# A change to a kernel

A Trainium2 kernel in Tile. Each change is traced through the code before it is run; then its result is given, and at the end why.

## The inputs

From the reference program:

~~~python
D_MODEL = 1024
BATCH = 1
SEQ = 1024
DEPTH = 1
HEAD_DIM = 64
RWKV_HEADS = 8
RWKV_WIDTH = RWKV_HEADS * HEAD_DIM
ATT_HEADS = 8
ATT_WIDTH = ATT_HEADS * HEAD_DIM
IDX_HEADS = 8
IDX_DIM = 64
DECAY_RANK = 64
AAA_RANK = 64
GATE_RANK = 128
MAX_TOPK = 256
Q_BLOCK = 128
ROPE_THETA = 10000.0
D_FF = ((8 * D_MODEL // 3 + 255) // 256) * 256
NORM_EPS = 1e-6
LNX_EPS = 64e-5
RWKV_COLS = 3 * RWKV_WIDTH + DECAY_RANK + AAA_RANK + GATE_RANK
ATT_COLS = 3 * ATT_WIDTH
IDX_COLS = IDX_HEADS * IDX_DIM + IDX_DIM + IDX_HEADS
GATE_COLS = 2 * D_MODEL
IN_COLS = RWKV_COLS + ATT_COLS + IDX_COLS + GATE_COLS
kernel_name = "hybrid_rwkv7_dsa_gated_block"
_drawn_inputs = setup_inputs
def setup_inputs(seed: int = 0) -> dict:
    key = jax.random.key(seed)
    ks = jax.random.split(key, 24)
    nrm = lambda k, shape, s: jax.random.normal(k, shape, jnp.float32) * s
    return {
        "x": jax.random.normal(ks[0], (BATCH, SEQ, D_MODEL), jnp.float32),
        "norm1_g": 1.0 + nrm(ks[1], (D_MODEL,), 0.05),
        "w_in": nrm(ks[2], (D_MODEL, IN_COLS), D_MODEL ** -0.5),
        "tshift_mu": jax.random.uniform(ks[3], (RWKV_COLS,), jnp.float32),
        "w_decay_up": nrm(ks[4], (DECAY_RANK, RWKV_WIDTH), 0.5 * DECAY_RANK ** -0.5),
        "w0": nrm(ks[5], (RWKV_WIDTH,), 0.5),
        "a_up": nrm(ks[6], (AAA_RANK, RWKV_WIDTH), 0.5 * AAA_RANK ** -0.5),
        "a0": nrm(ks[7], (RWKV_WIDTH,), 0.5),
        "g_up": nrm(ks[8], (GATE_RANK, RWKV_WIDTH), GATE_RANK ** -0.5),
        "k_k": 0.85 + nrm(ks[9], (RWKV_WIDTH,), 0.05),
        "k_a": 1.0 + nrm(ks[10], (RWKV_WIDTH,), 0.05),
        "r_k": nrm(ks[11], (RWKV_HEADS, HEAD_DIM), 0.1),
        "lnx_g": 1.0 + nrm(ks[12], (RWKV_WIDTH,), 0.05),
        "lnx_b": nrm(ks[13], (RWKV_WIDTH,), 0.01),
        "w_o_rwkv": nrm(ks[14], (RWKV_WIDTH, D_MODEL), RWKV_WIDTH ** -0.5),
        "w_o_att": nrm(ks[15], (ATT_WIDTH, D_MODEL), ATT_WIDTH ** -0.5),
        "w_out": nrm(ks[16], (D_MODEL, D_MODEL), D_MODEL ** -0.5),
        "norm2_g": 1.0 + nrm(ks[17], (D_MODEL,), 0.05),
        "w_ffn_in": nrm(ks[18], (D_MODEL, 2 * D_FF), D_MODEL ** -0.5),
        "w_ffn_out": nrm(ks[19], (D_FF, D_MODEL), D_FF ** -0.5),
        "normf_g": 1.0 + nrm(ks[20], (D_MODEL,), 0.05),
    }
def setup_inputs(seed=0):
    import zlib
    import numpy as np
    out = dict(_drawn_inputs(seed))
    spreads = {}
    factors = {'w_decay_up': 2.862, 'k_k': 50.771, 'k_a': 2.728, 'lnx_g': 3.531, 'lnx_b': 25.071}
    for name, (base, spread) in spreads.items():
        noise = np.random.default_rng([zlib.crc32(name.encode()), seed]).standard_normal(out[name].shape)
        drawn = base * np.exp(spread * noise) if base else spread * noise
        out[name] = __import__('jax').numpy.asarray(drawn.astype(out[name].dtype))
    for name, factor in factors.items():
        out[name] = (out[name] * factor).astype(out[name].dtype)
    return out
~~~

## The kernel

This version passes the check below. Parts that the changes do not touch are left out, as marked.

~~~python
import math
from collections import deque
from contextlib import ExitStack
import numpy as np
import concourse.bass as bass
import concourse.tile as tile
from concourse import mybir
from concourse._compat import with_exitstack
F32 = mybir.dt.float32
F32R = mybir.dt.float32r
BF16 = mybir.dt.bfloat16
U32 = mybir.dt.uint32
AF = mybir.ActivationFunctionType
ALU = mybir.AluOpType
AX = mybir.AxisListType
D = 1024
S = 1024
HT = 512
NFF = 22
GROUPS = [(0, 8), (8, 8), (16, 6)]
TOPK = 256
C1 = math.exp(-0.5)
NEG = -3.0e38
BIG = 1.0e30
CT_R, CT_K, CT_V, CT_WA, CT_GD = 0, 4, 8, 12, 13
CT_Q, CT_AK, CT_AV = 14, 18, 22
CT_IQ, CT_IK = 26, 30
CT_GA, CT_GB = 31, 39
NCT = 47
P_N1, P_N2, P_NF, P_MU, P_W0, P_A0, P_KK, P_KA, P_LG, P_LB, P_RK = 0, 8, 16, 24, 38, 42, 46, 50, 54, 58, 62
NPAR = 66
K_ID, K_ONE, K_CAUS, K_BO = range(4)
@with_exitstack
def block_kernel(ctx: ExitStack, tc: tile.TileContext, ins: dict, outT: bass.AP, stop=None, dbg=None):
    nc = tc.nc
    V, A, G, T, SY = nc.vector, nc.scalar, nc.gpsimd, nc.tensor, nc.sync
    cp = ctx.enter_context(tc.tile_pool(name="cp", bufs=1))
    wp = ctx.enter_context(tc.tile_pool(name="wp", bufs=2))
    tp = ctx.enter_context(tc.tile_pool(name="tp", bufs=4))
    dp = ctx.enter_context(tc.tile_pool(name="dp", bufs=1, space=bass.MemoryType.DRAM))
    psA = ctx.enter_context(tc.tile_pool(name="psA", bufs=3, space=bass.MemoryType.PSUM))
    psM = ctx.enter_context(tc.tile_pool(name="psM", bufs=5, space=bass.MemoryType.PSUM))
    kc = cp.tile([128, 2, 128], F32, name="kc")
    SY.dma_start(kc, ins["consts"][:, 0:2, :])
    ident, ones = kc[:, K_ID, :], kc[:, K_ONE, :]
    par = cp.tile([128, NPAR], F32, name="par")
    SY.dma_start(par, ins["params"])
    omu = cp.tile([128, 14], F32, name="omu")
    V.tensor_scalar(omu, par[:, P_MU:P_MU + 14], -1.0, 1.0, op0=ALU.mult, op1=ALU.add)
    hb = cp.tile([128, 16], F32, name="hb")
# ... lines 51 to 53 left out
    mhalf = cp.tile([128, 16], F32, name="mhalf")
    V.memset(mhalf, -0.5)
    widx = cp.tile([128, 8, 8], F32, name="widx")
    halo = cp.tile([128, 14], F32, name="halo")
    def scratch(name, shape):
        return [dp.tile(shape, F32, name=f"{name}{h}") for h in range(2)]
    d_rw = {ct: dp.tile([n, 128, S], F32, name=f"d_rw{ct}")
# ... lines 61 to 66 left out
    d_g = scratch("d_g", [16, 128, HT])
    d_h = scratch("d_h", [8, 128, HT])
    d_ya = scratch("d_ya", [4, 128, HT])
    d_yb = scratch("d_yb", [4, 128, HT])
    d_n = [dp.tile([64, 32, 32], F32, name=f"d_n{q}") for q in range(4)]
    d_w = [dp.tile([64, 32, 32], F32, name=f"d_w{q}") for q in range(4)]
    def acc():
        return psA.tile([128, HT], F32, tag="acc", name="acc")
    def mix():
        return psM.tile([128, HT], F32, tag="mix", name="mix")
    def tmp():
        return tp.tile([128, HT], F32, tag="tmp", name="tmp")
    def split(hi, lo, x):
        A.activation(hi, x, AF.Copy)
        V.tensor_tensor(lo, x, hi.bitcast(F32), op=ALU.subtract)
    def weights(src, nk=8):
        with tc.high_priority():
            st = wp.tile([128, nk, 128], F32, tag="wst", name="wst", bufs=3)
            SY.dma_start(st, src)
            hi = wp.tile([128, nk, 128], F32R, tag="whi", name="whi")
            lo = wp.tile([128, nk, 128], F32R, tag="wlo", name="wlo")
            split(hi, lo, st)
        return hi, lo
    def mm3(ps, w, act, nk=8, wk=0, ak=0, tok=None):
        whi, wlo = w
        ahi, alo = act
        tok = slice(0, HT) if tok is None else tok
        for k in range(nk):
            T.matmul(ps, whi[:, wk + k, :], ahi[:, ak + k, tok], start=k == 0, stop=False)
            T.matmul(ps, whi[:, wk + k, :], alo[:, ak + k, tok], start=False, stop=False)
            if k % 2:
                yield 4
        for k in range(nk):
            T.matmul(ps, wlo[:, wk + k, :], ahi[:, ak + k, tok], start=False, stop=k == nk - 1)
            if k % 4 == 3 or k == nk - 1:
                yield k % 4 + 1
    fill = deque()
    credit = [0]
    def pump(n):
        credit[0] += n
        while credit[0] > 0 and fill:
            try:
                credit[0] -= next(fill[0])
            except StopIteration:
                fill.popleft()
        if not fill:
            credit[0] = 0
    def run(*gens):
        for g in gens:
            for _ in g:
                pass
    def blend(a, b, n, m):
        a, b = iter(a), iter(b)
        while a is not None or b is not None:
            for _ in range(n):
                if a is not None:
                    y = next(a, None)
                    if y is None:
                        a = None
                    else:
                        yield y
            for _ in range(m):
                if b is not None:
                    y = next(b, None)
                    if y is None:
                        b = None
                    else:
                        yield y
    def act_tiles(pool, tag, tags=None):
        hi, lo = ((tags or (f"{tag}hi", f"{tag}lo"))[i] for i in range(2))
        return (pool.tile([128, 8, HT], F32R, tag=hi, name=f"{tag}hi"),
                pool.tile([128, 8, HT], F32R, tag=lo, name=f"{tag}lo"))
    def opened(side, name, **kw):
        stack = ExitStack()
        return stack, stack.enter_context(tc.tile_pool(name=name, bufs=1, side=side, reuse_waits="tile", **kw))
    class Sumsq:
        def __init__(self, h):
            self.h = h
            self.acc = tp.tile([128, HT], F32, tag="sacc", name="sacc", bufs=1)
        def add(self, k):
            if k == 0:
                A.activation(self.acc, self.h[:, 0, :], AF.Square)
            else:
                sq = tmp()
                A.activation(sq, self.h[:, k, :], AF.Square)
                V.tensor_tensor(self.acc, self.acc, sq, op=ALU.add)
        def apply(self, gcol, emit):
            h = self.h
            yield -10
            ss = mix()
            for t in range(4):
                T.matmul(ss[:, 2 * t:2 * t + 2], self.acc[:, t * 128:(t + 1) * 128], ones[:, 0:2],
                         start=True, stop=True)
            rs = tp.tile([128, 8], F32, tag="rs", name="rs", bufs=1)
            V.tensor_scalar(rs, ss[:, 0:8], 1.0 / D, 1e-6, op0=ALU.mult, op1=ALU.add)
            rs2 = tp.tile([128, 8], F32, tag="rs2", name="rs2", bufs=1)
            G.tensor_tensor(rs2, rs, mhalf[:, 0:8], op=ALU.pow)
            dg = tmp()
            for t in range(4):
                V.tensor_scalar(dg[:, t * 128:(t + 1) * 128], ident, rs2[:, 2 * t:2 * t + 1], None, op0=ALU.mult)
            yield -18
            rb = mix()
            for t in range(4):
                T.matmul(rb[:, t * 128:(t + 1) * 128], ones, dg[:, t * 128:(t + 1) * 128], start=True, stop=True)
            for k in range(8):
                u = tmp()
                V.scalar_tensor_tensor(u, h[:, k, :], par[:, gcol + k:gcol + k + 1], rb, op0=ALU.mult, op1=ALU.mult)
                emit(k, u)
            yield -16
        def split(self, gcol, tiles):
            hi, lo = tiles
            return self.apply(gcol, lambda k, u: split(hi[:, k, :], lo[:, k, :], u))
    def load_x(half, pool, tag):
        h = pool.tile([128, 8, HT], F32, tag=tag, name="h")
        src = ins["xT"][:, half * HT:(half + 1) * HT].rearrange("(k p) t -> p k t", p=128)
        for j in range(8):
            SY.dma_start(h[:, j, :], src[:, j, :])
        return h
    def norm1(half, pool, u):
        sq = Sumsq(load_x(half, pool, f"h{half}"))
        for k in range(8):
            sq.add(k)
        run(sq.split(P_N1, u))
    def proj(ct, us, out, off=0, between=None):
        w = weights(ins["w_in"][ct])
        for half, u in enumerate(us):
            if half == 1 and between:
                between()
            ps = acc()
            o = off if half == 0 else 0
            yield from mm3(ps[:, :HT - o], w, u, tok=slice(o, HT))
            out(half, ps)
    def stage(pool, dt=F32):
        return pool.tile([128, 2, HT], dt, tag="stg", name="stg", bufs=2)
    def proj_rwkv(us, pj):
        for g0, n in ((CT_WA, 1), (CT_GD, 1), (CT_K, 4), (CT_R, 4), (CT_V, 4)):
            for j in range(n):
                ct = g0 + j
                st = stage(pj)
                mu = par[:, P_MU + ct:P_MU + ct + 1]
                pss = []
                def out(half, ps):
                    s = st[:, half, :]
                    A.activation(s, ps, AF.Copy, scale=omu[:, ct:ct + 1])
                    V.scalar_tensor_tensor(s[:, 1:], ps[:, :HT - 1], mu, s[:, 1:], op0=ALU.mult, op1=ALU.add)
                    if half == 0:
                        A.activation(halo[:, ct:ct + 1], ps[:, HT - 1:HT], AF.Copy)
                    else:
                        V.scalar_tensor_tensor(s[:, 0:1], halo[:, ct:ct + 1], mu, s[:, 0:1],
                                               op0=ALU.mult, op1=ALU.add)
                yield from proj(ct, us, out)
                SY.dma_start(d_rw[g0][j], st.rearrange("p h t -> p (h t)"))
    def rope(cs, ps, half, off=0, scale=1.0, rows=128):
        n = HT - off
        t0 = half * HT + off
        dst, s = tmp(), tmp()
        for j in range(rows // 32):
            A.activation(s[32 * j:32 * j + 32, :n], ps[32 * (j ^ 1):32 * (j ^ 1) + 32, :n], AF.Copy, scale=scale)
        r = slice(0, rows)
        V.scalar_tensor_tensor(dst[r, :n], ps[r, :n], scale, cs[r, 0, t0:t0 + n], op0=ALU.mult, op1=ALU.mult)
        V.tensor_tensor(s[r, :n], s[r, :n], cs[r, 1, t0:t0 + n], op=ALU.mult)
        V.tensor_tensor(dst[r, :n], dst[r, :n], s[r, :n], op=ALU.add)
        return dst
    def stack(st, x, n):
        for e in range(2):
            a, b = slice(64 * e, 64 * e + 64), slice(64 - 64 * e, 128 - 64 * e)
            A.activation(st[a, e, :n], x[a, :n], AF.Copy)
            V.tensor_tensor(st[b, e, :n], x[a, :n], st[a, e, :n].bitcast(F32), op=ALU.subtract)
    def proj_idx(us, pj, cp2, cs, between):
        raws = []
        def out_k(half, ps):
            raw = cp2.tile([128, HT], F32, tag=f"raw{half}", name="raw")
            A.activation(raw, ps, AF.Copy)
            raws.append(raw)
            ik = rope(cs, ps, half, rows=64)
            kst = stage(pj, F32R)
            split(kst[0:64, 0, :], kst[0:64, 1, :], ik[0:64, :])
            SY.dma_start(d_ik[half].rearrange("c p t -> p c t"), kst[0:64, :, :].bitcast(F32))
        yield from proj(CT_IK, us, out_k, between=between)
        off = 256
        for j in range(4):
            def out_q(half, ps):
                o = off if half == 0 else 0
                st = stage(pj, F32R)
                stack(st, rope(cs, ps, half, o), HT - o)
                SY.dma_start(d_iq[half][2 * j:2 * j + 2, :, o:].rearrange("h p t -> p h t"),
                             st[:, :, :HT - o].bitcast(F32))
            yield from proj(CT_IQ + j, us, out_q, off=off)
        for half in range(2):
            pt = mix()
# ... lines 257 to 261 left out
            yield 4
    def proj_qkv(us, pj, cs):
        for j in range(4):
            def out_k(half, ps):
                kst = stage(pj, F32R)
                split(kst[:, 0, :], kst[:, 1, :], rope(cs, ps, half))
                SY.dma_start(d_k[half][j:j + 5:4].rearrange("c p t -> p c t"), kst.bitcast(F32))
            yield from proj(CT_AK + j, us, out_k)
        for j in range(4):
            def out_q(half, ps):
                st = stage(pj, F32R)
                stack(st, rope(cs, ps, half, scale=0.125), HT)
                SY.dma_start(d_q[half][2 * j:2 * j + 2].rearrange("h p t -> p h t"), st.bitcast(F32))
            yield from proj(CT_Q + j, us, out_q)
        def flip(raw, half, j):
            pt = mix()
            for t in range(4):
                T.transpose(pt[:, t * 128:(t + 1) * 128], raw[:, t * 128:(t + 1) * 128], ident)
            st = stage(pj)
            A.activation(st[:, 0, :], pt, AF.Copy)
            SY.dma_start(d_v[half][:, :, j * 128:(j + 1) * 128].rearrange("t p c -> p t c"),
                         st[:, 0, :].rearrange("p (t c) -> p t c", t=4))
        prev = []
        for j in range(4):
            def out_v(half, ps):
                if prev:
                    flip(*prev.pop())
                raw = tmp()
                A.activation(raw, ps, AF.Copy)
                prev.append((raw, half, j))
            yield from proj(CT_AV + j, us, out_v)
        yield -6
        flip(*prev.pop())
        yield 4
    def proj_gates(half, u):
        for g in range(16):
            def out(_, ps):
                t = tmp()
                A.activation(t, ps, AF.Tanh, scale=0.5)
                SY.dma_start(d_g[half][g], t)
            yield from proj(CT_GA + g, [u], out)
    state = cp.tile([128, 4, 64], F32, tag="S", name="S", bufs=2)
    V.memset(state, 0.0)
    sref = [state]
    def rwkv_consts(p):
        blk = p.tile([128, 128], F32, name="blk")
        SY.dma_start(blk, ins["consts"][:, K_BO, :])
        cmask = p.tile([128, 192], F32, name="cmask")
        SY.dma_start(cmask, ins["cmask"])
        wup = p.tile([128, 512], F32, name="wup")
        SY.dma_start(wup, ins["wa_up"])
        gup = p.tile([128, 512], F32, name="gup")
        SY.dma_start(gup, ins["g_up"])
        rmask = p.tile([128, 256], F32, name="rmask")
        SY.dma_start(rmask, ins["rmask"])
        ind2 = p.tile([128, 2], F32, name="ind2")
        SY.dma_start(ind2, ins["ind2"])
        ind8 = p.tile([8, 512], F32, name="ind8")
        SY.dma_start(ind8, ins["ind8"])
        return blk, cmask, wup, gup, rmask, ind2, ind8
    def rwkv(half, p, consts):
        blk, cmask, wup, gup, rmask, ind2, ind8 = consts
        def t4(tag, shape=(128, 4, 256)):
            return p.tile(list(shape), F32, tag=tag, name=tag)
        for q in range(2 * half, 2 * half + 2):
            c0 = q % 2 * 256
            def load(tag, ct, n):
                t = p.tile([128, n, 256], F32, tag=tag, name=tag)
                SY.dma_start(t, d_rw[ct][:, :, q * 256:(q + 1) * 256].rearrange("c p t -> p c t"))
                return t
# ... lines 332 to 335 left out
            v = load("v", CT_V, 4)
            pump(16)
            th = wa[0:64, :]
            A.activation(th, wa[0:64, :], AF.Tanh)
            L = t4("x1")
            for c in range(2):
                ps = mix()
                for e in range(2):
# ... lines 344 to 346 left out
                    A.activation(L[:, ct, :], ps[:, e * 256:(e + 1) * 256], AF.Tanh, scale=0.5,
                                 bias=hb[:, ct:ct + 1])
            ta = t4("x2")
            for c in range(2):
                ps = mix()
                for e in range(2):
# ... lines 353 to 355 left out
                    A.activation(ta[:, ct, :], ps[:, e * 256:(e + 1) * 256], AF.Tanh, scale=0.5,
                                 bias=hb[:, 4 + ct:5 + ct])
            sg = gd
            A.activation(sg, gd, AF.Tanh, scale=0.5)
# ... lines 360 to 363 left out
            P = p.tile([128, 4, 4, 65], F32, tag="P", name="P")
# ... lines 365 to 369 left out
            PC = p.tile([128, 4, 4], F32, tag="PC", name="PC")
# ... lines 371 to 380 left out
            UV = [p.tile([128, 2, 512], F32, tag=f"UV{i}", name="UV") for i in range(2)]
# ... lines 382 to 392 left out
            nr = p.tile([128, 16], F32, tag="nr", name="nr")
            V.tensor_scalar(nr, ps[:, 0:16], 1e-24, None, op0=ALU.max)
            nr2 = p.tile([128, 16], F32, tag="nr2", name="nr2")
            G.tensor_tensor(nr2, nr, mhalf, op=ALU.pow)
            pump(26)
            ps = mix()
            for t in range(2):
                T.transpose(ps[0:8, t * 128:(t + 1) * 128], nr2[:, t * 8:(t + 1) * 8], ident)
            nrT = p.tile([8, 256], F32, tag="nrT", name="nrT")
            A.activation(nrT, ps[0:8, 0:256], AF.Copy)
            pump(6)
            for c in range(2):
                ps = mix()
# ... lines 406 to 411 left out
            AR = p.tile([128, 4, 4, 2, 64], F32, tag="AR", name="AR")
# ... lines 413 to 419 left out
            BK = [p.tile([128, 2, 2, 4, 64], F32, tag=f"BK{c}", name="BK") for c in range(2)]
# ... lines 421 to 432 left out
            bon = v
            pump(40)
            for c in range(2):
                ps = mix()
                for e in range(2):
                    ct = 2 * c + e
                    T.matmul(ps[:, e * 256:(e + 1) * 256], blk, rk[:, ct, :], start=True, stop=True)
                V.tensor_tensor(bon[:, 2 * c:2 * c + 2, :], v[:, 2 * c:2 * c + 2, :],
                                ps.rearrange("p (c t) -> p c t", c=2), op=ALU.mult)
            MT = []
            for c in range(4):
                pr, pa = divmod(c, 2)
                m = p.tile([128, 8, 128], F32, tag=f"x{c}", name="MT")
                pss = [mix(), mix()]
                for hh in range(4):
                    for g in range(2):
                        h = 2 * hh + g
                        ct, ro = h // 2, slice((h % 2) * 64, (h % 2) * 64 + 64)
                        T.matmul(pss[g][:, hh * 128:(hh + 1) * 128],
                                 BK[ct // 2][ro, ct % 2, pr, 2 * pa:2 * pa + 2, :].rearrange("p s t -> p (s t)"),
                                 AR[ro, ct, c, :, :].rearrange("p s t -> p (s t)"), start=True, stop=True)
                for g in range(2):
                    V.tensor_tensor(m[:, g::2, :], pss[g].rearrange("p (h t) -> p h t", h=4),
                                    cmask[:, 64 - 64 * pa:192 - 64 * pa].unsqueeze(1).to_broadcast([128, 4, 128]),
                                    op=ALU.mult)
                MT.append(m)
                ba = 64 - 64 * pa
                for b in range(2):
                    i0 = (c * 2 + b) * 8
                    SY.dma_start(d_n[q][i0:i0 + 8].rearrange("h s t -> s h t"),
                                 m[ba + 32 * b:ba + 32 * b + 32, :, ba + 32 * b:ba + 32 * b + 32])
            NAT = []
            for pr in range(2):
                n = p.tile([128, 2, 512], F32, tag=f"x{4 + pr}", name="NAT")
                for pa in range(2):
                    ps = mix()
                    for ct in range(4):
                        T.transpose(ps[:, ct * 128:(ct + 1) * 128],
                                    BK[ct // 2][:, ct % 2, pr, 2 * pa:2 * pa + 2, :].rearrange("p s t -> p (s t)"),
                                    ident)
                    A.activation(n[:, pa, :], ps, AF.Copy)
                NAT.append(n)
            pump(150)
            N = p.tile([64, 32, 32], F32, tag="x6", name="N")
            SY.dma_start(N, d_n[q])
            W = p.tile([64, 32, 32], F32, tag="x7", name="W")
            V.tensor_scalar(W, N, -1.0, None, op0=ALU.mult)
            V.memset(W.rearrange("p a b -> p (a b)")[:, 0:1024:33], 1.0)
            tw = p.tile([64, 256], F32, tag="tw", name="tw")
            for l in range(1, 31):
                m = 31 - l
                o = tw[:, 0:l * m].rearrange("p (a b) -> p a b", a=l)
                V.tensor_tensor(o, W[:, 0:l, l:l + 1].to_broadcast([64, l, m]),
                                N[:, l:l + 1, l + 1:32].to_broadcast([64, l, m]), op=ALU.mult)
                V.tensor_tensor(W[:, 0:l, l + 1:32], W[:, 0:l, l + 1:32], o, op=ALU.subtract)
            SY.dma_start(d_w[q], W)
            TT = p.tile([128, 2, 8, 64], F32, tag="BK0", name="TT")
            TZ = p.tile([128, 2, 2, 8, 32], F32, tag="BK1", name="TZ")
            for pa in range(2):
                ba = 64 - 64 * pa
                V.memset(TT[ba + 32:ba + 64, :, :, 0:32], 0.0)
                for pr in range(2):
                    for b in range(2):
                        i0 = ((pr * 2 + pa) * 2 + b) * 8
                        SY.dma_start(TT[ba + 32 * b:ba + 32 * b + 32, pr, :, 32 * b:32 * b + 32],
                                     d_w[q][i0:i0 + 8].rearrange("h j i -> j h i"))
                    V.transpose(TZ[ba:ba + 32, 0, pr, :, :], TT[ba:ba + 32, pr, :, 0:32])
            both = [(h, pa, 64 - 64 * pa, 64 * pa) for h in range(8) for pa in range(2)]
            hd = [(h, h // 2, slice((h % 2) * 64, (h % 2) * 64 + 64), slice(h * 64, h * 64 + 64)) for h in range(8)]
            for pr in range(2):
                ps = mix()
                for h, pa, ba, kb in both:
                    T.matmul(ps[ba + 32:ba + 64, h * 32:(h + 1) * 32], MT[2 * pr + pa][ba:ba + 32, h, ba + 32:ba + 64],
                             TZ[ba:ba + 32, 0, pr, h, :], start=True, stop=True)
                for ba in (64, 0):
                    A.activation(TZ[ba + 32:ba + 64, 1, pr, :, :],
                                 ps[ba + 32:ba + 64, 0:256].rearrange("p (h t) -> p h t", h=8), AF.Copy)
            def inner(pr):
                ps = mix()
                for h, pa, ba, kb in both:
                    hc = hd[h][3]
                    T.matmul(ps[ba:ba + 64, hc], MT[2 * pr + pa][kb:kb + 64, h, ba:ba + 64],
                             UV[pr][kb:kb + 64, pa, hc], start=True, stop=True)
                rhs = p.tile([128, 512], F32, tag="rhs", name="rhs")
                A.activation(rhs, ps, AF.Copy)
                return rhs
            rhs = inner(0)
            pump(4)
            for pr in range(2):
                ps = mix()
# ... lines 523 to 528 left out
            def finish(pr, yc, y2):
# ... lines 530 to 536 left out
                for ct in range(4):
                    A.activation(yT[:, ct, :], pt[:, ct * 128:(ct + 1) * 128], AF.Identity,
                                 scale=par[:, P_LG + ct:P_LG + ct + 1], bias=par[:, P_LB + ct:P_LB + ct + 1])
                V.tensor_tensor(yT, yT, bon[:, :, pr * 128:(pr + 1) * 128], op=ALU.add)
                V.tensor_tensor(yT, yT, pg.rearrange("p (c t) -> p c t", c=4), op=ALU.mult)
                SY.dma_start(d_ya[half][:, :, c0 + pr * 128:c0 + (pr + 1) * 128].rearrange("c p t -> p c t"), yT)
            late = None
            for pr in range(2):
                yb = p.tile([128, 2, 512], F32, tag=("P", "x6")[pr], name="yb")
                yc, y2 = yb[:, 0, :], yb[:, 1, :]
                for pa in range(2):
# ... lines 548 to 555 left out
                    for g in range(2):
# ... lines 557 to 559 left out
                        A.activation(y2.rearrange("p (c g t) -> p c g t", c=4, g=2)[kb:kb + 64, :, g, :],
                                     a4[kb:kb + 64], AF.Copy)
                    pump(6)
                    ps = mix()
                    for h, ct, ro, hc in hd:
# ... lines 565 to 570 left out
                    else:
                        pump(6)
                    ps = mix()
                    for h, ct, ro, hc in hd:
                        T.matmul(ps[ro, ct * 64:ct * 64 + 64], NAT[pr][:, pa, hc], UV[pr][:, pa, hc],
                                 start=True, stop=True)
                    new = cp.tile([128, 4, 64], F32, tag="S", name="S", bufs=2)
# ... lines 578 to 580 left out
                    if pa == 0:
                        pump(7)
                py = mix()
                for h, pa, ba, kb in both:
# ... lines 585 to 589 left out
                mn = p.tile([128, 8], F32, tag="mn", name="mn", bufs=2)
# ... lines 591 to 596 left out
                vr = p.tile([128, 8], F32, tag="vr", name="vr", bufs=2)
                V.tensor_reduce(vr, y2.rearrange("p (h t) -> p h t", h=8), axis=AX.X, op=ALU.add)
                V.tensor_scalar(vr, vr, 1.0 / 64, 64e-5, op0=ALU.mult, op1=ALU.add)
                rs = p.tile([128, 8], F32, tag="yrs", name="yrs", bufs=2)
                G.tensor_tensor(rs, vr, mhalf[:, 0:8], op=ALU.pow)
                V.tensor_tensor(yh, yh, rs.unsqueeze(2).to_broadcast([128, 8, 64]), op=ALU.mult)
                late = pr, yc, y2
            pump(40)
            finish(*late)
    def pieces(n):
        m = -(-n // 512)
        return [(i * (n // m), n // m) for i in range(m)]
    blocks_of = [range(4 * h, 4 * h + 4) for h in range(2)]
    def masks(bp):
        caus = bp.tile([128, 128], F32, name="caus")
        SY.dma_start(caus, ins["consts"][:, K_CAUS, :])
        bias = {}
        for b in range(8):
            bias[b] = bp.tile([128, (b + 1) * 128], BF16, name=f"bias{b}")
            if b < 2:
                V.memset(bias[b], 0.0)
                V.tensor_scalar(bias[b][:, b * 128:], caus, BIG / 3.0e38, None, op0=ALU.mult)
        return caus, bias
    def scores(p, caus):
        ik = p.tile([128, 2, S], F32R, name="ik")
        for h in range(2):
            for e in range(2):
                SY.dma_start(ik[64 * e:64 * e + 64, :, h * HT:(h + 1) * HT].bitcast(F32),
                             d_ik[h].rearrange("c p t -> p c t"))
        sc = {}
        for b in range(2, 8):
            n = (b + 1) * 128
            iq = p.tile([128, 8, 128], F32R, tag="iq", name="iq", bufs=2)
            o = (b % 4) * 128
            SY.dma_start(iq.bitcast(F32), d_iq[b // 4][:, :, o:o + 128].rearrange("h p t -> p h t"))
            s = p.tile([128, n], F32, tag=f"sc{b}", name="sc")
            for c, w in pieces(n):
                for h in range(8):
                    ps = mix()
                    for i in range(2):
                        T.matmul(ps[:, :w], iq[:, h, :], ik[:, i, c:c + w], start=i == 0, stop=i == 1)
                    rl = p.tile([128, 512], F32, tag="rl", name="rl", bufs=3)
                    A.activation(rl[:, :w], ps[:, :w], AF.Relu)
                    if h == 0:
                        V.tensor_scalar(s[:, c:c + w], rl[:, :w], widx[:, b, 0:1], 0.0, op0=ALU.mult, op1=ALU.add)
                    else:
                        V.scalar_tensor_tensor(s[:, c:c + w], rl[:, :w], widx[:, b, h:h + 1], s[:, c:c + w],
                                               op0=ALU.mult, op1=ALU.add)
                    pump(2)
            V.tensor_tensor(s[:, n - 128:n], s[:, n - 128:n], caus, op=ALU.add)
            sc[b] = s
        return sc
    def select(p, scs, bias):
        blocks, sc = list(scs), list(scs.values())
        nb, nk = len(blocks), S
        def small(tag, dt=F32):
            return p.tile([128, nb], dt, tag=tag, name=tag)
        Tk = small("Tk", U32)
        V.memset(Tk, 0)
        mk = small("mk", U32)
        V.memset(mk, 0x80000000)
        cnt = small("cnt")
        junk = p.tile([128, nk], BF16, tag="junk", name="junk")
        f = small("f", U32)
        kb = small("kb", U32)
        for bit in range(31, -1, -1):
            V.scalar_tensor_tensor(f, Tk, 1 << bit, mk, op0=ALU.bitwise_or, op1=ALU.bitwise_xor)
            for i, s in enumerate(sc):
                V.tensor_scalar(junk[:, :s.shape[1]], s, f.bitcast(F32)[:, i:i + 1], None, op0=ALU.is_ge,
                                op1=ALU.add, accum_out=cnt[:, i:i + 1])
            V.tensor_scalar(kb, cnt, TOPK - 0.5, float(1 << bit), op0=ALU.is_ge, op1=ALU.mult)
            V.tensor_tensor(Tk, Tk, kb, op=ALU.bitwise_or)
            pump(38)
            if bit == 31:
                neg = small("neg")
                V.tensor_scalar(neg, cnt, TOPK - 0.5, float(0x7fffff00), op0=ALU.is_lt, op1=ALU.mult)
                negu = small("negu", U32)
                V.tensor_copy(negu, neg)
                V.tensor_tensor(mk, mk, negu, op=ALU.bitwise_or)
                V.tensor_scalar(negu, negu, 8, None, op0=ALU.logical_shift_right)
                V.tensor_tensor(mk, mk, negu, op=ALU.bitwise_or)
        V.tensor_tensor(f, Tk, mk, op=ALU.bitwise_xor)
        tau = f.bitcast(F32)
        for i, s in enumerate(sc):
            n = s.shape[1]
            t, r = tau[:, i:i + 1], cnt[:, i:i + 1]
            eq = p.tile([128, nk], F32, tag="eq", name="eq")
            V.tensor_scalar(eq[:, :n], s, t, None, op0=ALU.is_equal)
            V.tensor_scalar(junk[:, :n], s, t, None, op0=ALU.is_gt, op1=ALU.add, accum_out=r)
            V.tensor_scalar(r, r, -1.0, TOPK + 0.5, op0=ALU.mult, op1=ALU.add)
            pre = p.tile([128, nk], F32, tag="pre", name="pre")
            V.tensor_tensor_scan(pre[:, :n], eq[:, :n], eq[:, :n], 0.0, op0=ALU.add, op1=ALU.max)
            V.scalar_tensor_tensor(eq[:, :n], pre[:, :n], r, eq[:, :n], op0=ALU.is_le, op1=ALU.mult)
            V.scalar_tensor_tensor(eq[:, :n], s, t, eq[:, :n], op0=ALU.is_gt, op1=ALU.add)
            V.tensor_scalar(bias[blocks[i]], eq[:, :n], BIG, -BIG, op0=ALU.mult, op1=ALU.add)
    def attend(half, p, bias):
        blocks, nk = blocks_of[half], (half + 1) * HT
        ind = p.tile([2, 128], F32, tag="ind", name="ind")
        SY.dma_start(ind, ins["ind2t"])
        def load(hp):
            k = p.tile([128, 2, 2, nk], F32R, tag="k", name="k", bufs=2)
# ... lines 698 to 702 left out
            q = p.tile([128, 2, HT], F32R, tag="q", name="q", bufs=1 + half)
            SY.dma_start(q.bitcast(F32), d_q[half][2 * hp:2 * hp + 2].rearrange("h p t -> p h t"))
            v = p.tile([128, nk // 128, 128], F32, tag="v", name="v", bufs=2)
# ... lines 706 to 708 left out
        def logits(hp, bi, e, kqv, sm):
# ... lines 710 to 712 left out
            L = p.tile([128, nk], F32, tag="L", name="L", bufs=4)
            mx = p.tile([128, 2], F32, tag="mx", name="mx", bufs=4)
            last = -NEG
            for ci, (c, w) in enumerate(pieces(n)):
                ps = mix()
                for i in range(2):
                    T.matmul(ps[:, :w], q[:, e, bi * 128:(bi + 1) * 128], k[:, i, e, c:c + w],
                             start=i == 0, stop=i == 1)
                V.tensor_tensor_reduce(L[:, c:c + w], ps[:, :w], bias[b][:, c:c + w], -1.0, last,
                                       ALU.add, ALU.min, mx[:, ci:ci + 1])
                last = mx[:, ci:ci + 1]
            A.activation(L[:, :n], L[:, :n], AF.Exp, scale=-1.0, bias=last, accum_out=sm[:, bi, e:e + 1])
            return L
        def turn(bi, L):
            b, pts = blocks[bi], []
            for c in range(0, b + 1, 4):
                w = min(4, b + 1 - c)
                ps = mix()
                for j in range(w):
                    T.transpose(ps[:, j * 128:(j + 1) * 128], L[:, (c + j) * 128:(c + j + 1) * 128], ident)
                pt = p.tile([128, 4, 128], F32, tag="pt", name="pt", bufs=4 + 4 * half)
                A.activation(pt[:, :w, :], ps[:, :w * 128].rearrange("p (j t) -> p j t", j=w), AF.Copy)
                pts.append(pt)
            return pts
        def values(bi, pts, kqv, py):
            b, v = blocks[bi], kqv[2]
            for j in range(b, -1, -1):
                for e in range(2):
                    T.matmul(py[64 * e:64 * e + 64, bi * 128:(bi + 1) * 128], v[:, j, 64 * e:64 * e + 64],
                             pts[e][j // 4][:, j % 4, :], start=j == b, stop=j == 0)
        def close1(sm):
            ri = p.tile([128, 4, 2], F32, tag="ri", name="ri", bufs=2)
            V.reciprocal(ri, sm)
            return ri
        def close2(ri):
            pr = mix()
            for bi in range(4):
                T.transpose(pr[0:2, bi * 128:(bi + 1) * 128], ri[:, bi, :], ident)
            rt = tmp()
            A.activation(rt[0:2, :], pr[0:2, :], AF.Copy)
            return rt
        def close3(rt, py, hp):
            pb = mix()
            T.matmul(pb, ind, rt[0:2, :], start=True, stop=True)
            rb = tmp()
            A.activation(rb, pb, AF.Copy)
            V.tensor_tensor(rb, py, rb, op=ALU.mult)
            SY.dma_start(d_yb[half][hp], rb)
# ... lines 761 to 763 left out
        for i in range(len(units) + 2):
            if i < len(units):
                hp, bi = units[i]
                if bi == 0:
                    kqv[hp] = load(hp)
                    sms[hp] = p.tile([128, 4, 2], F32, tag="sm", name="sm", bufs=3)
                Ls[i] = []
            for e in range(2):
                if i < len(units):
                    Ls[i].append(logits(hp, bi, e, kqv[hp], sms[hp]))
                    yield 5
                if 0 <= i - 1 < len(units):
                    ptss.setdefault(i - 1, []).append(turn(units[i - 1][1], Ls[i - 1][e]))
                    yield 4
            if i >= 2:
                hp2, bi2 = units[i - 2]
                if bi2 == 0:
                    pys[hp2] = mix()
                values(bi2, ptss.pop(i - 2), kqv[hp2], pys[hp2])
                if bi2 == 3:
                    ri = close1(sms[hp2])
                yield 4
                if bi2 == 3:
                    closing.append((2, hp2, ri))
                elif closing:
                    stage_, hp3, x = closing.pop()
                    if stage_ == 2:
                        closing.append((3, hp3, close2(x)))
                    else:
                        close3(x, pys[hp3], hp3)
        while closing:
            yield -6
            stage_, hp3, x = closing.pop()
            if stage_ == 2:
                closing.append((3, hp3, close2(x)))
            else:
                close3(x, pys[hp3], hp3)
    def merge(half, zp, zs):
        yt = yhi, ylo = act_tiles(zp, "y", ("s0", "s1"))
        mt = act_tiles(zp, "m", ("s2", "s3"))
        for j in range(8):
            t = tmp()
            SY.dma_start(t, (d_ya if j < 4 else d_yb)[half][j % 4])
            split(yhi[:, j, :], ylo[:, j, :], t)
        yield -30
        for d in range(8):
            w = weights(ins["w_o"][d])
            ga, gb = tmp(), tmp()
            SY.dma_start(ga, d_g[half][d])
            SY.dma_start(gb, d_g[half][8 + d])
            pa = acc()
            yield from mm3(pa, w, yt, nk=4)
            V.scalar_tensor_tensor(ga, ga, 1.0, pa, op0=ALU.add, op1=ALU.mult)
            pb = acc()
            yield from mm3(pb, w, yt, nk=4, wk=4, ak=4)
            V.scalar_tensor_tensor(gb, gb, 1.0, pb, op0=ALU.add, op1=ALU.mult)
            V.tensor_tensor(ga, ga, gb, op=ALU.add)
            V.tensor_scalar(ga, ga, 0.5, None, op0=ALU.mult)
            split(mt[0][:, d, :], mt[1][:, d, :], ga)
        yield -10
        h = load_x(half, zp, "s0")
        sq = Sumsq(h)
        for d in range(8):
            ps = acc()
            yield from mm3(ps, weights(ins["w_out"][d]), mt)
            V.tensor_tensor(h[:, d, :], h[:, d, :], ps, op=ALU.add)
            SY.dma_start(d_h[half][d], h[:, d, :])
            sq.add(d)
        zs.append(act_tiles(zp, "z", ("s1", "s2")))
        yield from sq.split(P_N2, zs[0])
    def ffn_in(f, z, gi):
        g0, gn = GROUPS[gi]
        for j in range(gn):
            pg = acc()
            yield from mm3(pg, weights(ins["w_ffn_in"][2 * (g0 + j)]), z)
            t = tmp()
            A.activation(t, pg, AF.Tanh, scale=0.5)
            V.scalar_tensor_tensor(t, t, 1.0, pg, op0=ALU.add, op1=ALU.mult)
            pu = acc()
            yield from mm3(pu, weights(ins["w_ffn_in"][2 * (g0 + j) + 1]), z)
            V.scalar_tensor_tensor(t, t, 0.5, pu, op0=ALU.mult, op1=ALU.mult)
            split(f[0][:, j, :], f[1][:, j, :], t)
    def ffn_out(half, zp, f, gi):
        gn = GROUPS[gi][1]
        final = gi == len(GROUPS) - 1
        if final:
            h = zp.tile([128, 8, HT], F32, tag="s1", name="h")
            sq = Sumsq(h)
        for d in range(8):
            w = weights(ins["w_fo1"][d] if final else ins["w_fo0"][gi, d], gn)
            t = h[:, d, :] if final else tmp()
            SY.dma_start(t, d_h[half][d])
            ps = acc()
            yield from mm3(ps, w, f, nk=gn)
            V.tensor_tensor(t, t, ps, op=ALU.add)
            if final:
                sq.add(d)
            else:
                SY.dma_start(d_h[half][d], t)
        if final:
            yield from sq.apply(P_NF, lambda k, u: SY.dma_start(
                outT[k * 128:(k + 1) * 128, half * HT:(half + 1) * HT], u))
    def ffn(half, zp, zs, kept):
        for gi in range(len(GROUPS)):
            f = act_tiles(zp, "f", ("s3", "s0"))
            yield from ffn_in(f, zs[0], gi)
            if gi < len(GROUPS) - 1:
                yield from ffn_out(half, zp, f, gi)
        kept.append(f)
    def chain(*gens):
        for g in gens:
            yield from g
    ctx.enter_context(tc.manual_schedule(engines={mybir.EngineType.PE}))
    su, us = [], []
    for half in (1, 0):
        st, up = opened("left", f"up{half}")
        su.append(st)
        us.insert(0, act_tiles(up, f"u{half}"))
    sb, bp = opened("right", "bp")
    caus, bias = masks(bp)
    sc_, cp2 = opened("right", "cs")
    cs = cp2.tile([128, 2, S], F32, name="cs")
    sx = [opened("right", f"xp{half}") for half in range(2)]
    norm1(0, sx[0][1], us[0])
    SY.dma_start(cs, ins["rope"])
    spj, pj = opened("left", "pj")
    run(proj_idx(us, pj, cp2, cs, lambda: norm1(1, sx[1][1], us[1])))
    for st, _ in reversed(sx):
        st.close()
    ss, sp = opened("right", "se")
    fill.append(chain(proj_rwkv(us, pj), proj_qkv(us, pj, cs), proj_gates(0, us[0])))
    pump(72)
    scs = scores(sp, caus)
    select(sp, scs, bias)
    run(*fill)
    fill.clear()
    ss.close()
    sc_.close()
    spj.close()
    su.pop().close()
    sr, rp = opened("right", "rw")
    consts = rwkv_consts(rp)
    with tc.tile_pool(name="at0", bufs=1, side="right", reuse_waits="tile") as ap:
        fill.append(blend(attend(0, ap, bias), proj_gates(1, us[1]), 2, 2))
        rwkv(0, rp, consts)
        run(*fill)
        fill.clear()
    su.pop().close()
    (sz0, zp0), z0, f0 = opened("left", "zp0"), [], []
    fill.append(chain(merge(0, zp0, z0), ffn(0, zp0, z0, f0)))
    rwkv(1, rp, consts)
    sr.close()
    with tc.tile_pool(name="at1", bufs=1, side="right", reuse_waits="tile") as ap:
        for n in attend(1, ap, bias):
            pump(max(n, 0))
        run(*fill)
        fill.clear()
    sb.close()
    (sz1, zp1), z1, f1 = opened("right", "zp1"), [], []
    run(merge(1, zp1, z1), ffn_out(0, zp0, f0[0], 2), ffn(1, zp1, z1, f1))
    run(ffn_out(1, zp1, f1[0], 2))
    sz1.close()
    sz0.close()
def _consts():
    i = np.arange(128)
    p, f = i[:, None], i[None, :]
    k = np.zeros((128, 4, 128), np.float32)
    k[:, K_ID] = p == f
    k[:, K_ONE] = 1.0
    k[:, K_CAUS] = np.where(f <= p, 0.0, NEG)
    k[:, K_BO] = (p // 64) == (f // 64)
    return k
def _rope():
    inv = (np.float32(1.0) / np.power(np.float32(10000.0), np.arange(32, dtype=np.float32) * np.float32(2.0)
                                      / np.float32(64.0))).astype(np.float32)
    ang = (np.arange(S, dtype=np.float32)[:, None] * inv[None, :]).astype(np.float32).astype(np.float64)
    r = np.zeros((128, 2, S), np.float32)
    r[:, 0] = np.tile(np.cos(ang).T, (4, 1))
    r[:, 1] = np.tile(np.concatenate([-np.sin(ang).T, np.sin(ang).T]), (2, 1))
    return r
def _layout(x, norm1_g, w_in, tshift_mu, w_decay_up, w0, a_up, a0, g_up, k_k, k_a, r_k,
            lnx_g, lnx_b, w_o_rwkv, w_o_att, w_out, norm2_g, w_ffn_in, w_ffn_out, normf_g):
    def cols(w):
        k, c = w.shape
        return np.ascontiguousarray(w.reshape(k // 128, 128, c // 128, 128).transpose(2, 1, 0, 3))
    def vec(v):
        return v.reshape(-1, 128).T
    a = {}
    a["xT"] = np.ascontiguousarray(x.reshape(S, D).T)
    o_att, o_idx, o_gate = 1792, 1792 + 1536, 1792 + 1536 + 584
    w = np.concatenate([w_in[:, :o_att], w_in[:, o_att:o_idx], w_in[:, o_idx:o_gate],
                        np.zeros((D, 56), w_in.dtype), w_in[:, o_gate:]], axis=1)
    a["w_in"] = cols(w)
    a["params"] = np.ascontiguousarray(np.concatenate(
        [vec(v) for v in (norm1_g, norm2_g, normf_g, tshift_mu, w0, a0, k_k, k_a, lnx_g, lnx_b, r_k.reshape(-1))],
        axis=1))
    a["consts"] = _consts()
    a["rope"] = _rope()
    s, t = np.arange(128)[:, None] % 64, np.arange(192)[None, :] % 64
    a["cmask"] = np.where((np.arange(192)[None, :] // 64) == 1, s <= t, s < t).astype(np.float32)
    a["wa_up"] = np.ascontiguousarray(np.concatenate([w_decay_up, a_up], axis=0))
    a["g_up"] = np.ascontiguousarray(g_up)
    a["rmask"] = np.tile((np.arange(256) % 64 != 0).astype(np.float32), (128, 1))
# ... lines 967 to 977 left out
def kernel(**inputs):
    import concourse.bacc as bacc
    from concourse.bass_utils import run_bass_kernel_spmd
    arrays = _layout(**{k: np.asarray(v) for k, v in inputs.items()})
    nc = bacc.Bacc("TRN2", target_bir_lowering=False, num_devices=1)
    ins = {k: nc.dram_tensor(f"in_{k}", v.shape, mybir.dt.from_np(v.dtype), kind="ExternalInput").ap()
           for k, v in arrays.items()}
    out = nc.dram_tensor("out_T", (D, S), F32, kind="ExternalOutput").ap()
    with tile.TileContext(nc) as tc:
        block_kernel(tc, ins, out)
    r = run_bass_kernel_spmd(nc, [{f"in_{k}": v for k, v in arrays.items()}], core_ids=[0])
# ... lines 989 to 991 left out
~~~

## The check

Each version is built for the chip and then run in the instruction-level simulator with its race detector on. The run must end, and the outputs must be finite and agree with the reference within bounds. A version can fail by a data race, a semaphore race, a deadlock, NaN or inf, wrong values, a read of memory that it has not written, or a refusal by the build. The simulator fills memory that was never written with NaN and refuses most reads of bytes that still belong to an earlier tile. Tile gives a tile its slot at its first write; tiles of one tag take their slots in the order in which the code first writes them, while other ready work may be reordered; a deadlock over slots is found when the kernel is built. The race detector takes semaphore waits and drains, with what follows from them, as order. Queue order serves between TensorE's matmuls and transposes, except in the row-tile case below; on another engine it does not order a compute instruction's write after an earlier compute instruction's read, whatever the distance. It also counts as data races, when nothing orders them, two engines on one PSUM bank and 32-partition quadrant, reads included; two matmuls from different row tiles of one tiling mode into one bank and quadrant; and two Pool instructions in which different Q7 cores both read or both write the same 16 partitions, the cores being counted from each operand's start partition. A wait on an engine's compute instruction covers its earlier compute instructions. Most reads of SBUF or PSUM bytes last written under another tensor's name are refused, padding included.

## Change 1, to the kernel above

~~~diff
--- before.py
+++ after.py
@@ -106,7 +106,7 @@
         credit[0] += n
         while credit[0] > 0 and fill:
             try:
-                credit[0] -= next(fill[0])
+                credit[0] -= abs(next(fill[0]))
             except StopIteration:
                 fill.popleft()
         if not fill:
@@ -115,6 +115,10 @@
         for g in gens:
             for _ in g:
                 pass
+    def run_over(gen):
+        for n in gen:
+            if n < 0:
+                pump(-n)
     def blend(a, b, n, m):
         a, b = iter(a), iter(b)
         while a is not None or b is not None:
@@ -142,7 +146,7 @@
     class Sumsq:
         def __init__(self, h):
             self.h = h
-            self.acc = tp.tile([128, HT], F32, tag="sacc", name="sacc", bufs=1)
+            self.acc = tp.tile([128, HT], F32, tag="sacc", name="sacc", bufs=2)
         def add(self, k):
             if k == 0:
                 A.activation(self.acc, self.h[:, 0, :], AF.Square)
@@ -152,7 +156,7 @@
                 V.tensor_tensor(self.acc, self.acc, sq, op=ALU.add)
         def apply(self, gcol, emit):
             h = self.h
-            yield -10
+            yield -18
             ss = mix()
             for t in range(4):
                 T.matmul(ss[:, 2 * t:2 * t + 2], self.acc[:, t * 128:(t + 1) * 128], ones[:, 0:2],
@@ -164,7 +168,7 @@
             dg = tmp()
             for t in range(4):
                 V.tensor_scalar(dg[:, t * 128:(t + 1) * 128], ident, rs2[:, 2 * t:2 * t + 1], None, op0=ALU.mult)
-            yield -18
+            yield -26
             rb = mix()
             for t in range(4):
                 T.matmul(rb[:, t * 128:(t + 1) * 128], ones, dg[:, t * 128:(t + 1) * 128], start=True, stop=True)
@@ -172,7 +176,7 @@
                 u = tmp()
                 V.scalar_tensor_tensor(u, h[:, k, :], par[:, gcol + k:gcol + k + 1], rb, op0=ALU.mult, op1=ALU.mult)
                 emit(k, u)
-            yield -16
+            yield -12
         def split(self, gcol, tiles):
             hi, lo = tiles
             return self.apply(gcol, lambda k, u: split(hi[:, k, :], lo[:, k, :], u))
@@ -472,7 +476,7 @@
                                     ident)
                     A.activation(n[:, pa, :], ps, AF.Copy)
                 NAT.append(n)
-            pump(150)
+            pump(215 + 25 * half)
             N = p.tile([64, 32, 32], F32, tag="x6", name="N")
             SY.dma_start(N, d_n[q])
             W = p.tile([64, 32, 32], F32, tag="x7", name="W")
@@ -891,36 +895,46 @@
     for st, _ in reversed(sx):
         st.close()
     ss, sp = opened("right", "se")
-    fill.append(chain(proj_rwkv(us, pj), proj_qkv(us, pj, cs), proj_gates(0, us[0])))
+    fill.append(chain(proj_rwkv(us, pj), proj_qkv(us, pj, cs)))
     pump(72)
     scs = scores(sp, caus)
+    fill.append(proj_gates(0, us[0]))
     select(sp, scs, bias)
-    run(*fill)
-    fill.clear()
     ss.close()
     sc_.close()
     spj.close()
-    su.pop().close()
     sr, rp = opened("right", "rw")
     consts = rwkv_consts(rp)
-    with tc.tile_pool(name="at0", bufs=1, side="right", reuse_waits="tile") as ap:
-        fill.append(blend(attend(0, ap, bias), proj_gates(1, us[1]), 2, 2))
-        rwkv(0, rp, consts)
-        run(*fill)
-        fill.clear()
+    at0 = []
+    def att0():
+        su.pop().close()
+        at0.append(opened("right", "at0"))
+        gates = proj_gates(1, us[1])
+        for _ in range(16):
+            yield next(gates)
+        yield from blend(attend(0, at0[0][1], bias), gates, 2, 2)
+    fill.append(att0())
+    rwkv(0, rp, consts)
+    run(*fill)
+    fill.clear()
+    at0[0][0].close()
     su.pop().close()
     (sz0, zp0), z0, f0 = opened("left", "zp0"), [], []
     fill.append(chain(merge(0, zp0, z0), ffn(0, zp0, z0, f0)))
     rwkv(1, rp, consts)
     sr.close()
     with tc.tile_pool(name="at1", bufs=1, side="right", reuse_waits="tile") as ap:
+        pump(90)
         for n in attend(1, ap, bias):
-            pump(max(n, 0))
+            pump(abs(n))
         run(*fill)
         fill.clear()
     sb.close()
     (sz1, zp1), z1, f1 = opened("right", "zp1"), [], []
-    run(merge(1, zp1, z1), ffn_out(0, zp0, f0[0], 2), ffn(1, zp1, z1, f1))
+    fill.append(ffn_out(0, zp0, f0[0], 2))
+    run_over(merge(1, zp1, z1))
+    fill.append(ffn(1, zp1, z1, f1))
+    run(*fill)
     run(ffn_out(1, zp1, f1[0], 2))
     sz1.close()
     sz0.close()
~~~

### Trace

1. The hunks in order.
 - `pump`: charges `abs(next(fill[0]))`, which alters where fill generators pause.
 - `run_over`: new; drives a generator and pumps `fill` on negative yields.
 - `sacc`: bufs 1 to 2, +2048 B per partition in `tp`.
 - `apply`: yields become -18, -26, -12; tags `rs`, `rs2`, `tmp`, `mix`.
 - `rwkv`: `pump(150)` becomes `pump(215 + 25 * half)`.
 - Main program: `proj_gates(0)` is a separate fill entry and `run(*fill)` before the closes is gone. `up0` closes and `at0` opens inside generator `att0`. `pump(90)` and `pump(abs(n))` go around `attend(1)`. `merge(1)` runs over `ffn_out(0, ..., 2)`, then `ffn(1)`.

2. Does the chain that uses `pj` and `cs` end before `spj.close()` and `sc_.close()`? `mm3` with nk=8 yields 4 at k=1,3,5,7 and 4 at k=3,7: 24. `proj` over two halves is 48. `proj_rwkv` has 1+1+4+4+4 = 14 columns: 672. `proj_qkv` has 12: 576, plus `yield -6` and `yield 4`, now charged as 10. Sum 1258. Supply: `pump(72)`; `scores` with pieces 1,1,2,2,2,2 = 10, times 8 heads times 2 = 160; `select` 32 × 38 = 1216. Sum 1448. The chain meets StopIteration with about 190 credits to spare, and the last `flip` comes before its last yield. So d_rw, d_q, d_k and d_v writes are all in the program before `rwkv(0)` and `attend(0)` read them, and no `pj` or `cs` tile is requested after closing.

3. Remaining gates: `proj_gates(0)` costs 16 × 24 = 384, of which about 190 run in `select`. The other 194 or so run inside `rwkv(0)`. It uses `us[0]`, `weights`, `acc` and `tmp`, none of them from `pj`, `cs` or `se`. `up0` stays open for it: its close sits in `att0`, queued behind `proj_gates(0)`. `fill` is first in, first out, and `fill.popleft()` happens only on StopIteration, so `su.pop().close()` runs after the last gate matmul has been written.

4. Which pool does that pop take? `su` was filled for half 1, then 0, so the first pop is `up0`, top of the left stack after `pj` is gone. The later pop in the main program is `up1`, after `run(*fill)` has forced `att0` to its end. On the right the stack is bp, rw, at0; `at0[0][0].close()` precedes `sr.close()`. `at0` cannot be empty there, since `att0` has started by then. Stack order holds on both sides.

5. `att0`: `gates` yields 6 times per column, 96 in all, so sixteen `next(gates)` cannot exhaust it. `at0[0][1]` is read after the append. `bias` was fully written in `masks` and `select`. `at0` bytes may cover old `up0` bytes; the last readers there are `proj_gates(0)` matmuls, earlier in the TensorE order, so waiting for them makes no cycle.

6. Space. Base: cp 3872, wp 12288+16384 = 28672, tp 8192+4096+64 = 12352; total 44896. bp is 9728.
 - se phase: 44896 + up 65536 + pj 8192 + 9728 + cs 12288 + se about 49920 = 190560.
 - Final phase: 44896 + 131072 = 175968.
 - at1 phase: 44896 + 65536 + 9728 + at1 about 82900 = about 203000.
 - at0 phase: at0 = k 16384, q 4096, v 4096, L 8192, pt 8192, ind 512, small 288 = 41760. With up1 32768 and bp the sum without rw is 129152.
 The Trainium skill gives about 208 KiB usable, leaving about 83,700 for rw.
 Printed rw tiles: constants 8480, x0 to x7 32768, v 4096, wa and gd 2048, P 4160, PC 64, UV 8192, nr pair 128, nrT 1024, AR 8192, BK 8192, tw 1024, rhs 2048, small 192; total 80608. That leaves about 3,100 for tiles in left-out lines, where the earlier code had about 5,100. A 2048 B `yT` with its own tag would fit. The total cannot be completed from the printed lines, so this stays a modest risk. Before `at0` opens, `up0` (32768) stands in place of 41760, which is less.

7. `apply` can now pause inside a fill. At -18 no mix is held. At -26 `ss` has been read and `dg` holds one of four `tmp` slots, its reader being a later TensorE matmul. Can the paused-over work need all four? `rwkv` shows no `tmp()`. `attend(1)` in 26 credits passes roughly one unit, needing at most `rt` and `rb`. That is three slots, so TensorE order does not lock.

8. `attend` in fill may now pause at its tail `yield -6`, holding `py`, then `rt`. Attention already holds `py` over whole units in the loop, two for a while at a change of hp, beside `rwkv`'s mixes. The tail holds fewer. The printed `rwkv` pumps come after their `ps` has been evacuated; lines 523 to 528, 530 to 536 and 565 to 570 are unseen.

9. `run_over(merge(1))`: pumps are 30+10+18+26+12 = 96. `ffn_out(0, ..., 2)` with nk=6 yields 12+6 = 18 per d, 144 for eight, so its own `apply` starts only in `run(*fill)`. Hence `rs` and `rs2` with bufs=1 are never wanted by two norms at once. At merge's negative yields no `acc` of merge's own is live. In the -26 pump, position about 58 to 84, one or two `sq` tmps are added to `dg`: at most three slots.

10. `sacc` here: `ffn_out(0)` writes its accumulator at k=0 in the first pump, and `merge(1)` writes its own later while the first still lives. Would a single slot lock TensorE? It would, but bufs=2 gives each a slot; `ffn_out(1)` takes one after both norms are written.

11. Data in the last phase: `f0[0]` exists since the at1 block ran `fill` out. `h` in tag `s1` of zp0 replaces `z` after `ffn_in`. `merge(1)` uses zp1 and d_h[1], `ffn_out(0)` uses zp0 and d_h[0]: disjoint. `zs[0]` in `ffn(1)` is read after merge has appended it. `f1[0]` is evaluated after `run(*fill)`.

12. Credit carry-over: `pump` ends with credit at or below zero, so no surplus shifts later work. `abs` cannot make an endless loop. In `norm1`, `run` ignores yields. The larger `pump(215 + 25 * half)` sits where NAT's `ps` has already been copied, so it holds no main PSUM tile.

13. Weighing: no fault is established. The arithmetic is unchanged; only the order of independent work moves. The riskiest new access is `at0` over `up0`'s bytes, closed by `fill.append(att0())` behind `proj_gates(0)` in a queue that advances only on StopIteration. What remains is the 2 KiB growth in the at0 phase and the unseen `rwkv` lines. A pass is expected.

Verdict before the run: it passes the check (chance of passing: 82 in 100).

### Result

The version passed the check. It also gave the right result on a Trainium2 chip.

## Why change 1 passed

A near version deadlocked:

~~~text
DeadlockException: Deadlock detected!
Tile sacc_12140 (needed by I-12174, InstActivation from kernel.py::152) is waiting for a slot of tag 'sacc' (without tag= or offset=, a tile's tag is its name) of pool 'tp' (bufs=1); all of that tag's slots are held by sacc_11724.
Tile tmp_12352 (needed by I-12353, InstActivation from kernel.py::155) is waiting for a slot of tag 'tmp' (without tag= or offset=, a tile's tag is its name) of pool 'tp' (bufs=4); all of that tag's slots are held by tmp_12208, tmp_12244, tmp_12280, tmp_12316.
[cut]
~~~

From that version to this one:

~~~diff
--- before.py
+++ after.py
@@ -147,5 +147,5 @@
         def __init__(self, h):
             self.h = h
-            self.acc = tp.tile([128, HT], F32, tag="sacc", name="sacc", bufs=1)
+            self.acc = tp.tile([128, HT], F32, tag="sacc", name="sacc", bufs=2)
         def add(self, k):
             if k == 0:
~~~

The easiest place to break is the last phase, where `run_over(merge(1, zp1, z1))` pumps `ffn_out(0, zp0, f0[0], 2)`. The first pump, 30 credits, passes the 18 credits of d=0, so `sq.add(0)` of `ffn_out(0)` takes a `sacc` slot. That slot is freed only by the `ss` matmuls in its `apply`. Merge's pumps total 30+10+18+26+12 = 96, and the eight columns cost 144, so that `apply` is written after merge's norm. Merge's own `sacc` is first written in between, and its `ss` matmuls come earlier in the TensorE order, which `manual_schedule` keeps as written.

With one slot the wait closes on itself; `bufs=2` gives each norm its own. The near version differs only there. Its message says `sacc_12140` waits while `sacc_11724` holds the slot. The ids suggest merge's and `ffn_out(0)`'s tiles: the held `tmp` tiles lie 36 ids apart, which suits merge's 24 matmuls per column better than 18. Those are likely the `sq` tiles of d=1 to 4, waiting for the add into the missing accumulator, with d=5 waiting as `tmp_12352`.

The rule, from the code's order and the message: under a fixed TensorE order, when all of a tag's slots are held, the TensorE work that a holder's release needs must be written before the TensorE work that depends on the waiting tile. The kernel before the change ran these generators one after another, so one slot was enough.

The trace in hindsight. The forecast was right. Step 10 decided it: "It would, but bufs=2 gives each a slot", with the 96 against 144 of step 9. One placement is false. Step 7: "`attend(1)` in 26 credits passes roughly one unit". Only merge(0) brings an `apply` into that fill; it costs 30+192+10+192+18+26+12 = 480, while the printed pumps of `rwkv(1)` outside its inner loops give 16+26+6+40+240+4+40 = 372 per quarter, 744 in two, so the `apply` is over before `attend(1)`. The other sums recount. The build settles the space doubt of step 6 and the pauses of step 8, both of which rested on left-out `rwkv` lines. Step 13 ranked `at0` over `up0` riskiest, although step 10 held the closer risk.

To carry over. When two generators that ran in sequence are interleaved under a fixed TensorE order, count for each shared tag how many tiles live from first write to last access at once, and compare with its `bufs`.
